# A change to a kernel

A Trainium2 kernel in Tile. Each change is traced through the code before it is run; then its result is given, and at the end why.

## The inputs

From the reference program:

~~~python
D_MODEL = 2048
BATCH = 1
SEQ = 512
DEPTH = 1
D_MIX = D_MODEL
SSM_WIDTH = D_MIX // 2
SSM_GROUP = 16
SSM_GROUPS = SSM_WIDTH // SSM_GROUP
SSM_STATE = 64
SSM_CHUNK = 128
DIFF_WIDTH = D_MIX // 4
DIFF_HEADS = 4
DIFF_HEAD_DIM = DIFF_WIDTH // (2 * DIFF_HEADS)
DIFF_V_DIM = 2 * DIFF_HEAD_DIM
XATTN_WIDTH = D_MIX - SSM_WIDTH - DIFF_WIDTH
XATTN_HEADS = 4
XATTN_HEAD_DIM = XATTN_WIDTH // XATTN_HEADS
MEM_TOKENS = 256
ROPE_THETA = 10000.0
Q_BLOCK = 128
NORM_EPS = 1e-6
MASK_VALUE = -1e30
_first_inputs = first_inputs
_narrow_inputs = first_inputs
DEPTH_2 = 2
CTX_LEN = 256
GRID_W = 64
D_MIX_2 = D_MODEL
HEAD_DIM = 128
ATTN_W = D_MIX_2 // 2
N_HEADS = ATTN_W // HEAD_DIM
N_KV_HEADS = 2
GQA_GROUP = N_HEADS // N_KV_HEADS
KV_W = N_KV_HEADS * HEAD_DIM
POOL_W = D_MIX_2 // 4
POOL_WINDOWS = (2, 4, 8, 16)
POOL_GROUPS = len(POOL_WINDOWS)
POOL_GC = POOL_W // POOL_GROUPS
FOURIER_W = D_MIX_2 - ATTN_W - POOL_W
FOURIER_GROUPS = 4
OFF_Q = 0
OFF_K = OFF_Q + ATTN_W
def setup_inputs(seed=0):
    out = dict(first_inputs(seed))
    for name, value in second_inputs(seed + 1).items():
        if name != "x":
            out[name + "_2"] = value
    return out
def setup_inputs(seed=0):
    import zlib
    import numpy as np
    out = dict(_drawn_inputs(seed))
    spreads = {}
    factors = {'b_glu': 4.925,
     'c_2': 8.0,
     'ctx_2': 8.0,
     'c_ctx_2': 8.0,
     'ada_w_2': 8.0,
     'ada_b_2': 53.067,
     'norm_g_2': 8.0,
     'w_in_2': 8.0,
     'q_norm_g_2': 64.0,
     'k_norm_g_2': 64.0,
     'pool_w_2': 8.0,
     'pool_scale_2': 8.0,
     'fourier_w_2': 8.0,
     'w_out_2': 8.0,
     'final_norm_g_2': 7.946}
    for name, (base, spread) in spreads.items():
        noise = np.random.default_rng([zlib.crc32(name.encode()), seed]).standard_normal(out[name].shape)
        drawn = base * np.exp(spread * noise) if base else spread * noise
        out[name] = __import__('jax').numpy.asarray(drawn.astype(out[name].dtype))
    for name, factor in factors.items():
        out[name] = (out[name] * factor).astype(out[name].dtype)
    return out
~~~

## The kernel

This version passes the check below. Parts that the changes do not touch are left out, as marked.

~~~python
import math
from contextlib import ExitStack
from types import SimpleNamespace
import numpy as np
import concourse.bass as bass
import concourse.tile as tile
from concourse import mybir
F32 = mybir.dt.float32
F32R = mybir.dt.float32r
I32 = mybir.dt.int32
AF = mybir.ActivationFunctionType
ALU = mybir.AluOpType
# ... lines 13 to 17 left out
N = 512
NC = 256
# ... lines 20 to 52 left out
def _shape_constants():
# ... lines 54 to 60 left out
    cs = np.zeros((128, 2, N), f32)
# ... lines 62 to 93 left out
def prepare(i):
# ... lines 95 to 122 left out
    sw = np.arange(128) ^ 32
    for l in range(2):
# ... lines 125 to 128 left out
        v[f"kgs{l}"] = i["k_norm_g_2"][l][sw][:, None]
# ... lines 130 to 139 left out
    o["vec"] = np.concatenate([np.asarray(v[n], f32).reshape(128, cc) for n, cc in VEC_COLS], 1)
    bc = np.zeros((8, 128, 4, 128), f32)
    for n, nm in enumerate(("ssm_b_re", "ssm_b_im", "ssm_c_re", "ssm_c_im")):
# ... lines 143 to 149 left out
        bc[:, :, n] = pad.reshape(8, 128, 128)
    o["ssm_bc"] = bc
    for nm in ("ident", "maskc", "axial", "dft_c", f"dft_n{N}", f"dft_n{NC}", "iota"):
# ... lines 153 to 158 left out
        self.slot = lambda k: k
# ... lines 160 to 176 left out
            self.b.count(self.name, op, a, kw)
        return issue
class Build:
# ... lines 180 to 185 stand in the diff
    def __init__(self, tc, I, out, dbg=None):
        self.tc, self.I, self.out = tc, I, out
        self.nc = SimpleNamespace(**{e: Engine(self, e) for e in self.COST})
# ... lines 189 to 194 stand in the diff
        self.stack = ExitStack()
        self.clock = 0.0
        self.bg = []
# ... lines 198 to 207 left out
    def t(self, pool, tag, shape, bufs=1, dt=F32):
        return pool.tile(list(shape), dt, tag=tag, name=self.nm(tag), bufs=bufs)
# ... lines 210 to 213 left out
    def mul(self, out, a, b, eng=None):
        self.tt(out, a, b, ALU.mult, eng)
    def add(self, out, a, b, eng=None):
        self.tt(out, a, b, ALU.add, eng)
    def sub(self, out, a, b, eng=None):
        self.tt(out, a, b, ALU.subtract, eng)
    def ts(self, out, a, s1, op0, s2=None, op1=None, eng=None):
        kw = {} if op1 is None else {"op1": op1}
# ... lines 222 to 224 left out
    def act(self, out, a, func, scale=1.0, bias=None, **kw):
        if bias is not None:
            kw["bias"] = bias
        self.nc.scalar.activation(out=out, in_=a, func=func, scale=scale, **kw)
    def load(self, out, in_):
        self.nc.sync.dma_start(out=out, in_=in_)
    def count(self, name, op, a, kw):
        aps = [x for x in (*a, *kw.values()) if hasattr(x, "tensor")]
        outs = [kw[k] for k in ("out", "accum_out") if kw.get(k) is not None] or [aps[0]]
        after = max([self.written.get(x.tensor.name, 0.0) for x in aps
                     if not any(x is o for o in outs)], default=0.0)
# ... lines 236 to 239 left out
        if name == "tensor":
# ... lines 241 to 244 left out
            self.clock = end = max(self.clock, after) + cost
        else:
            end = max(self.free[name], self.clock, after) + fixed + per * size
# ... lines 248 to 253 left out
    def mm(self, out, lhsT, rhs, start, stop):
        self.nc.tensor.matmul(out, lhsT, rhs, start=start, stop=stop)
    def tr(self, out, in_, ident=None):
        self.nc.tensor.transpose(out, in_, self.ident if ident is None else ident)
    def mm3(self, out, l, r, start, stop):
        self.mm(out, l[0], r[0], start, False)
        self.mm(out, l[0], r[1], False, False)
        self.mm(out, l[1], r[0], False, stop)
    def psum(self, tag, n, room):
        while len(self.live[tag]) >= room:
            yield 0
        pool = {"mm": self.pmm, "tp": self.ptp, "V": self.ps_, "pv": self.ppv}[tag]
        p = self.t(pool, tag, [128, n], bufs=room)
        self.live[tag].append(p.tensor.name)
# ... lines 268 to 273 stand in the diff
                l.remove(p.tensor.name)
    def vec(self, name, k=None):
        o, c = VOFF[name]
        if k is None:
            return self.vt[:, o:o + c]
        return self.vt[:, o + k:o + k + 1]
    def split(self, hi, lo, src, lo_eng=None):
        self.nc.scalar.copy(hi, src)
        self.sub(lo, src, hi.bitcast(F32), lo_eng)
    def g_split(self, r, src):
        self.nc.scalar.copy(r[0], src)
        yield
        self.sub(r[1], src, r[0].bitcast(F32))
    def conv(self, Hk, src, scale=None, bias=None):
        hi, lo = Hk
        if scale is not None:
            self.act(hi, src, AF.Copy, scale=scale)
            self.stt(lo, src, scale, hi.bitcast(F32), ALU.mult, ALU.subtract)
        elif bias is not None:
            self.act(hi, src, AF.Identity, bias=bias)
            self.stt(lo, src, bias, hi.bitcast(F32), ALU.add, ALU.subtract)
        else:
            self.split(hi, lo, src)
    def h_tile(self, k, n, H):
        if n == N:
            return (self.t(self.hp, f"hh{k}", [128, N], dt=F32R),
                    self.t(self.hp, f"hl{k}", [128, N], dt=F32R))
        j = k // 2
        if ("pair", j) not in H:
            H["pair", j] = (self.t(self.hp, f"hh{j}", [128, 2, NC], dt=F32R),
                            self.t(self.hp, f"hl{j}", [128, 2, NC], dt=F32R))
        hi, lo = H["pair", j]
        return hi[:, k % 2], lo[:, k % 2]
    def hl(self, pool, tag, n, bufs=1):
        return (self.t(pool, tag + "h", [128, n], bufs=bufs, dt=F32R),
                self.t(pool, tag + "l", [128, n], bufs=bufs, dt=F32R))
    def spawn(self, gen, now=True):
        f = Work(gen, self.cur.ready if self.cur.gen else 0.0)
        self.bg.append(f)
        if now:
            self.advance(f)
        return f
# ... lines 316 to 322 left out
    def advance(self, f):
        outer, self.cur = self.cur, f
        try:
            us = next(f.gen)
            f.paced = bool(us)
            f.wake = f.ready + self.SLACK if us is None else self.clock + us
        except StopIteration:
            self.bg[:] = [g for g in self.bg if g is not f]
        self.cur = outer
    def tick(self, us=0.0):
        self.clock += us
        assert self.clock < 1e4, "work beside the products waits for ever"
        for f in list(self.bg):
            if f.wake <= self.clock and not (f.paced and self.behind() > self.CALM):
                self.advance(f)
    def behind(self):
        return max(self.free[e] for e in ("vector", "scalar", "gpsimd")) - self.clock
    def calm(self):
        while self.behind() > self.LIMIT:
            yield 0
    def done(self, engine, n):
# ... lines 344 to 350 stand in the diff
    def join(self, *fs):
        while self.alive(fs):
            self.tick(0.7)
    def chain(self, gen, lane=0):
        self.lanes[lane].append(gen)
    def run_lane(self, lane):
        while self.lanes:
            if lane:
                yield from lane[0]
                lane.pop(0)
            else:
                yield 0
    def drain(self):
        while any(self.lanes):
            self.tick(0.7)
    def wplan(self, name, mts, order, n):
        for mt in mts:
            for ci in order:
                self.plan.append((name, mt, ci, n))
    def wload(self, i):
        name, mt, ci, n = self.plan[i]
        raw = self.t(self.wp, "raw", [128, 512], bufs=self.PD)
        self.load(raw, self.I[name][mt, ci])
        self.wraw.append(raw)
    def wsplit(self, i):
        n = self.plan[i][3]
        raw = self.wraw.pop(0)
        hi = self.t(self.wp, "whi", [128, 512], bufs=self.PF + 1, dt=F32R)
# ... lines 379 to 385 stand in the diff
        self.cur = outer
        self.wq.append((hi, lo))
    def wahead(self):
        while self.wl < min(self.wi + self.PD, len(self.plan)):
            self.wload(self.wl)
            self.wl += 1
        while self.ws < min(self.wi + self.PF, len(self.plan)):
            self.wsplit(self.ws)
            self.ws += 1
    def wget(self, key):
# ... lines 396 to 398 left out
        return self.wq.pop(0)
    def gemm(self, name, mt, H, n, order):
        while len(self.live["mm"]) > 1:
            self.tick(0.5)
        ps = self.t(self.pmm, "mm", [128, n], bufs=2)
        self.live["mm"].append(ps.tensor.name)
        ks = lambda a: [order[a] * 4 + kk for kk in range(4)] if a < len(order) else []
        H.need(ks(0) + ks(1))
        for a, ci in enumerate(order):
            hi, lo = self.wget((name, mt, ci, n))
            while lo.tensor.name not in self.written:
# ... lines 410 to 412 left out
            for kk in range(4):
                s = slice(kk * 128, kk * 128 + 128)
                self.mm3(ps, (hi[:, s], lo[:, s]), H[ci * 4 + kk],
# ... lines 416 to 438 left out
        ps = yield from self.g_tp()
# ... lines 440 to 454 left out
        ps = yield from self.g_tp()
# ... lines 456 to 458 left out
    def g_sumsq(self, tiles, n, pool, acc):
        for k, t in enumerate(tiles):
# ... lines 461 to 463 left out
            sq = self.t(pool, "sq", [128, n], bufs=2)
            self.act(sq, t, AF.Square)
            if k == len(tiles) - 1:
                return sq
            self.add(acc, acc, sq, self.either(n))
            yield n * 0.002
    def round_(self, out, a, s, off=0.0):
        self.ts(out, a, s, ALU.mult, off, ALU.add)
        self.ts(out, out, MAGIC, ALU.add, MAGIC, ALU.subtract)
    def g_expm1(self, pool, x, w):
        T = lambda tag: self.t(pool, tag, [128, w])
# ... lines 475 to 498 left out
    def build(self):
        nc, I = self.nc, self.I
# ... lines 501 to 505 left out
        self.ap = self.pool("adaw", bufs=1)
        self.pmm = self.pool("pmm", bufs=1, space=PSUM)
        self.dp = self.pool("dram", bufs=1, space=DRAM)
        self.plan, self.wq, self.wraw = [], [], []
# ... lines 510 to 522 stand in the diff
        self.wplan("w_glu", range(8), o2, N)
        self.wplan("w_out", range(16), o4r, N)
        mid = list(range(12, 20)) + list(range(28, 36))
        self.lseq = []
# ... lines 527 to 530 left out
        self.wplan("w2_in0", lkv + self.lseq, o4r, NC)
        self.wplan("w2_out0", range(16), o4r, NC)
        self.wplan("w2_in0", lkv + self.lseq, o4r, N)
        self.wplan("w2_out0", range(16), o4r, N)
        self.wplan("w2_in1", lkv, o4r, NC)
# ... lines 536 to 540 left out
        self.xc1d = self.t(self.dp, "xc1d", [16, 128, NC])
        self.gsd = self.t(self.dp, "gsd", [8, 128, N])
        with self.tc.manual_schedule():
            self.vt = self.t(self.cp, "vec", [128, NVEC])
            self.load(self.vt, I["vec"])
# ... lines 546 to 549 left out
            runners = [self.spawn(self.run_lane(lane)) for lane in self.lanes]
# ... lines 551 to 565 left out
    def ada(self):
# ... lines 567 to 570 left out
        def fetch():
            l, q, m = jobs.pop(0)
            ws.append(self.t(self.ap, "adaw", [128, 512], bufs=2))
            self.load(ws[-1], self.I[f"ada{l}"][m, q])
        fetch()
        for l, q, g in parts:
# ... lines 577 to 582 stand in the diff
            for v in range(2):
                th = self.t(self.ap, "adat", [128, 512])
                self.act(th, cb[v], AF.Tanh, scale=0.5)
                yield
                self.stt(cb[v], th, 1.0, cb[v], ALU.add, ALU.mult)
            for m in (range(32), range(32, 48))[g]:
                while self.ada_gap is None:
# ... lines 590 to 592 left out
                w = ws.pop(0)
                for v in range(1 if (l, g) == (1, 1) else 2):
                    out = av[:, v, m:m + 1]
                    nc.vector.tensor_tensor_reduce(
                        out=self.t(self.ap, "adat", [128, 512]), in0=w, in1=cb[v], scale=0.5,
                        scalar=out if q else self.vec(f"ada_b{l}", m),
                        op0=ALU.mult, op1=ALU.add, accum_out=out)
                self.ada_n += 1
                yield self.ada_gap or 5
# ... lines 602 to 606 left out
    def ada_until(self, name):
        gap, self.ada_gap = self.ada_gap, 0.1
        while not hasattr(self, name):
            self.tick(1.4)
        self.ada_gap = gap
    def g_transpose_v(self, pool, tag, vt, n, box, bufs=1):
# ... lines 613 to 616 left out
        ps = yield from self.g_tp()
# ... lines 618 to 622 left out
    def g_rope(self, tmp, src, n, cos, ssin, g=None, gs=None):
        nc = self.nc
        sw, a = tmp(), tmp()
        for j in range(4):
            d = 32 * (j ^ 1)
            nc.scalar.copy(sw[d:d + 32, :], src[32 * j:32 * j + 32, :])
        if g is None:
            self.mul(a, src, cos)
        else:
            self.stt(a, src, g, cos, ALU.mult, ALU.mult)
# ... lines 633 to 642 stand in the diff
        self.act(th, ps, AF.Tanh, scale=0.5)
        yield
        self.stt(th, th, 1.0, ps, ALU.add, ALU.mult)
        self.over(ps)
    def g_silu2b(self, s, th, ps, B):
# ... lines 648 to 650 left out
        self.act(th, s, AF.Tanh, scale=0.5)
        yield
        self.stt(s, th, 1.0, s, ALU.add, ALU.mult)
    def attn_out(self, pool, ptiles, vh, keys, q0s, n, tag="pt"):
        pv = yield from self.psum("pv", 512, self.pvb)
        todo = None
        for a in range(len(keys) + 1):
            nxt = None
            if a < len(keys):
# ... lines 660 to 666 left out
                r = self.hl(pool, tag, n, bufs=2)
                r = (r[0][:, :w], r[1][:, :w])
                self.nc.scalar.copy(r[0], tp[:, :w])
                nxt = (a, q0, r)
            if todo is not None:
# ... lines 672 to 674 left out
            if nxt is not None:
                yield
                self.sub(nxt[2][1], tp[:, :w], nxt[2][0].bitcast(F32))
# ... lines 678 to 681 left out
    def block1(self):
        nc, I = self.nc, self.I
# ... lines 684 to 707 left out
        def norm_m():
            sq = yield from self.g_sumsq(mt_, NC, mp, acc)
            B = yield from self.g_bcast([acc, sq], NC, D)
            yield
            nc.scalar.copy(Bm, B)
            self.over(B)
        def conv_x(Hk, k):
            g = self.vec("norm_pre", k)
            self.act(Hk[0], xt[k], AF.Copy, scale=g)
            self.stt(Hk[1], xt[k], g, Hk[0].bitcast(F32), ALU.mult, ALU.subtract)
        HX = Lazy(self, N, conv_x)
        def norm_x():
            for k in range(KT):
                xt.append(self.t(self.xp, f"mx{k}", [128, N]))
                self.load(xt[k], I["xT"][:, k])
                if k % 4 == 3:
                    yield 2
            sq = yield from self.g_sumsq(xt, N, mp, accx)
            B = yield from self.g_bcast([accx, sq], N, D)
            yield
            nc.scalar.copy(Bx, B)
# ... lines 729 to 731 left out
        def early_x():
            while len(xt) < KT:
# ... lines 734 to 738 left out
        def kv_evac(m, ps):
            vt = self.t(mp, "vt", [128, NC], bufs=8)
            nc.scalar.copy(vt, ps)
            self.over(ps)
            yield
            while self.alive([fm]):
                yield 0
            self.mul(vt, vt, Bm)
            if m < 4:
                kk = self.hl(kvp, f"mk{m}", NC)
# ... lines 749 to 751 left out
            else:
                yield from self.g_transpose_v(kvp, f"mv{m}", vt, NC, mv)
        fk = []
        fm = self.spawn(norm_m())
        fx = self.spawn(norm_x())
        fs = [self.spawn(early_x()), self.spawn(self.ssm_prepare(qp, mp), now=False)]
        for m, ps in self.gemms("w_kv", range(8), H, NC, o4):
            fk.append(self.spawn(kv_evac(m, ps)))
        self.join(fx, *fs, *fk)
        es_cx.close()
# ... lines 762 to 768 stand in the diff
        mask = self.t(ap, "maskc", [128, 128])
        self.load(mask, I["maskc"])
        maskr = self.t(ap, "maskr", [128, 128], dt=F32R)
        identr = self.t(ap, "identr", [128, 128], dt=F32R)
        nc.vector.tensor_copy(identr, self.ident)
        self.later(lambda: nc.vector.tensor_copy(maskr, mask), self.clock + 4)
        tmp = lambda: self.t(ap, "r_t", [128, N], bufs=4)
        def prep():
            while 7 not in H.H:
# ... lines 778 to 782 left out
        fprep = self.spawn(prep(), now=False)
        cur = {}
        self.passed = set()
        by0 = {self.b1(*a): a for a in self.seq0}
        def qx(h, ps):
            while h and ("m", h - 1) not in self.passed:
                yield 0
            q = self.hl(ap, "mq", N)
            M[12 + h] = self.t(self.xp, f"mx{12 + h}", [128, N])
# ... lines 792 to 797 left out
            self.chain(self.mem_attention(ap, h, q, mk[h], mv[h], M[12 + h]), 1)
        def vd(h, ps, box):
            while h > 1 and ("v", h - 2) not in self.passed:
# ... lines 801 to 805 left out
        def qk(kind, h, ps):
            back = {"qd": 1, "kd": 2}[kind]
            while not hasattr(self, "sin1") or (h >= back and ("d", h - back) not in self.passed):
                yield 0
            a = yield from self.g_rope(tmp, ps, N, self.cos1, self.sin1)
            r = self.hl(ap, kind, N, bufs=2 if kind == "kd" else 1)
            yield from self.g_split(r, a)
            yield
            cur[kind] = r
            if kind == "qd":
                M[8 + h] = self.t(self.xp, f"mx{8 + h}", [128, N])
                self.chain(self.diff_attention(ap, h, dict(cur), sub8, maskr, identr, M[8 + h]))
        def gx(h, ps):
            th = tmp()
            yield from self.g_silu2b(th, tmp(), ps, Bx)
            yield
            while ("mo", h) not in self.passed:
                yield 0
            self.mul(M[12 + h], M[12 + h], th, self.either(N))
        fs = []
        for m, ps in self.gemms("w_in", [self.b1(*a) for a in self.seq0], H, N, o4r):
            kind, h = by0[m]
            if kind == "vd":
                cur["vd"] = []
                g = vd(h, ps, cur["vd"])
            else:
                g = {"qx": qx, "gx": gx}.get(kind, lambda h, ps: qk(kind, h, ps))(h, ps)
            fs.append(self.spawn(g))
        self.join(*fs)
        self.drain()
        es_a.close()
# ... lines 837 to 844 stand in the diff
        self.load(self.iota, I["iota"])
        self.halfpi = self.t(sp_, "halfpi", [128, 1])
        nc.vector.memset(self.halfpi, math.pi / 2)
        self.mquart = self.t(sp_, "mquart", [128, 1])
        nc.vector.memset(self.mquart, -0.25)
# ... lines 850 to 856 stand in the diff
            y[i] = self.t(self.xp, f"mx{i}", [128, N])
            u32 = self.t(sp_, "u32", [128, 2, NC], bufs=2)
            self.mul(u32, ps.rearrange("p (n s) -> p s n", s=2),
                     self.Bx.rearrange("p (n s) -> p s n", s=2))
            self.over(ps)
            yield
            u = (self.t(sp_, "uh", [128, 2, NC], dt=F32R), self.t(sp_, "ul", [128, 2, NC], dt=F32R))
            yield from self.g_split(u, u32)
            yield
            up = [self.t(sp_, f"up{j}", [128, NC], bufs=2, dt=F32R) for j in range(4)]
            for j in range(4):
                for b in range(4):
                    self.load(up[j][32 * b:32 * b + 32].bitcast(F32),
                              u[b % 2][32 * j:32 * j + 32, b // 2].bitcast(F32))
# ... lines 871 to 890 stand in the diff
        es_s.close()
        es_q.close()
        for i in range(8):
            self.dbg("y_s", y[i], lambda d: d[i])
        for s in range(8, 16):
            self.dbg("mix1", M[s], lambda d: d[s])
        self.ada_gap = 2.4
# ... lines 898 to 900 left out
        HO = Lazy(self, N, lambda Hk, k: self.conv(Hk, y[k], scale=0.125) if k < 8
                  else self.conv(Hk, M[k], scale=0.5))
        HG.slot = HO.slot = lambda k: (k + 8) % 16
        hb = self.t(gp, "hb", [128, 8])
        self.ts(hb, self.vec("b_glu"), 0.5, ALU.mult)
        def glu(i, ps, g):
            th = self.t(gp, "gth", [128, N], bufs=2)
            self.act(th, ps, AF.Tanh, scale=0.5, bias=hb[:, i:i + 1])
            self.over(ps)
            yield
            self.stt(y[i], th, 1.0, g, ALU.add, ALU.mult)
            done[0] += 1
        def gates():
            for i in range(8):
                g = self.t(gp, "gsl", [128, N], bufs=3)
                self.load(g, self.gsd[i])
                yield
                self.mul(g, g, y[i], self.either(N))
                gl.append(g)
                while len(gl) > done[0] + 2:
# ... lines 921 to 924 left out
        gl, fs, done = [], [], [0]
        fs.append(self.spawn(gates(), now=False))
        HG.need(range(4))
        for i, ps in self.gemms("w_glu", range(8), HG, N, o2):
            while len(gl) <= i:
                self.tick(0.5)
            fs.append(self.spawn(glu(i, ps, gl[i])))
        self.join(*fs)
# ... lines 933 to 935 left out
    def gate_late(self, m, th):
        self.mul(m, m, th, self.nc.gpsimd)
        yield 0.1
    def ssm_prepare(self, keep, pool):
# ... lines 940 to 942 left out
        T = lambda tag: self.t(keep if tag in kept else pool, tag, [128, w])
# ... lines 944 to 947 left out
        mul, add, sub, ts, stt = self.mul, self.add, self.sub, self.ts, self.stt
        yield from self.g_expm1(pool, log_dt, w)
        dt = self.exp_last
        a, th = T("a"), T("th")
# ... lines 952 to 966 left out
        cc = [(-1.0) ** n / math.factorial(2 * n) for n in range(9)]
# ... lines 968 to 974 left out
        ts(c1, h2, cc[8], ALU.mult, cc[7], ALU.add)
        for n in range(6, -1, -1):
            mul(c1, c1, h2)
            ts(c1, c1, cc[n], ALU.add)
# ... lines 979 to 985 left out
        nr, ni, ar = T("nr"), T("ni"), T("ar")
# ... lines 987 to 989 left out
        ts(ar, nr, 1.0, ALU.add)
# ... lines 991 to 1003 left out
        sub(zi, t1, t2)
# ... lines 1005 to 1008 left out
        m2 = T("m2")
        mul(m2, mag, mag)
        g, g1, g2 = T("g"), T("g1"), T("g2")
        ts(g, r, 1.0 / math.pi, ALU.mult)
        ts(g1, g, 384.0, ALU.add, 384.0, ALU.subtract)
        sub(g2, g, g1)
        self.S = dict(ar=ar, ai=ni, mai=mai, zr=zr, mzi=mzi, m2=m2, g=g, g1=g1, g2=g2)
    def coef_next(self, pool, i):
# ... lines 1017 to 1023 stand in the diff
        P = nc.gpsimd
        def col(nm):
            return S[nm][:, 4 * i:4 * i + 4].unsqueeze(2).to_broadcast([128, 4, 32])
        def dot(out, a, xa, b, xb, op):
            t = self.t(pool, "cm", [128, 4, 32])
            mul(out, col(a), xa, P)
            mul(t, col(b), xb, P)
            self.tt(out, out, t, op, P)
        bb = self.t(pool, "bb", [128, 2, 4, 2, 2, 32], bufs=2)
        b0, b1 = [[bb[:, c, :, s, 0, :] for c in range(2)] for s in range(2)]
        dot(b1[0], "zr", br, "mzi", bi, ALU.add)
        dot(b1[1], "mzi", br, "zr", bi, ALU.subtract)
        yield
# ... lines 1037 to 1050 stand in the diff
            yield 0
        yield from self.calm()
        bb, cc = self.coef[i]
# ... lines 1054 to 1060 stand in the diff
            for n in range(2):
                for jj in range(4):
                    self.mm(kps[32 * jj:32 * jj + 32], bb[:, n, jj, 1, 0], cc[n][:, jj],
                            n == 0, n == 1)
            k0 = self.t(pool, "k0", [128, 32], bufs=2)
            nc.scalar.copy(k0, kps)
            self.k0[i] = k0
        yield
        self.sub(bt[1], tp[:, :256], bt[0].bitcast(F32))
        self.over(tp)
        yield
        self.bt[i, j] = bt
    def ssm_tables(self, pool, p):
        S = self.S
        yield from self.calm()
        kk, wv = self.t(pool, "tk", [128, 256]), self.t(pool, "tw", [128, 256])
        a1, a2 = self.t(pool, "ta", [128, 256], bufs=2), self.t(pool, "ta", [128, 256], bufs=2)
        cs = self.t(pool, "tcs", [128, 2, 256], bufs=2)
        self.round_(kk, self.iota, S["g"][:, p:p + 1], -0.125)
        self.stt(wv, self.iota, S["g1"][:, p:p + 1], kk, ALU.mult, ALU.subtract)
        self.stt(wv, self.iota, S["g2"][:, p:p + 1], wv, ALU.mult, ALU.add)
        yield
        self.act(a1, wv, AF.Abs)
        self.act(cs[:, 0], a1, AF.Sin, scale=-2.0 * math.pi, bias=self.halfpi)
        self.act(a2, wv, AF.Abs, bias=self.mquart)
        self.act(cs[:, 1], a2, AF.Sin, scale=-2.0 * math.pi, bias=self.halfpi)
# ... lines 1087 to 1097 stand in the diff
            p = 4 * i + j
            while (i, j) not in self.bt or p not in self.tables:
                yield 0
            yield from self.calm()
            bt, cs = self.bt.pop((i, j)), self.tables.pop(p)
            V = (yield from self.psum("V", 512, 2)).rearrange("p (c n) -> p c n", c=2)
            for c in range(2):
# ... lines 1105 to 1147 stand in the diff
                self.mm(yp[32 * j:32 * j + 32, 1, :], cc[n][:, j], xs[j][:, n, 1:], n == 0, n == 1)
        for n in range(2):
            for j in range(4):
                self.mm(yp[32 * j:32 * j + 32, 0, :], cc[2 + n][:, j], xs[j][:, n, :256],
                        n == 0, False)
# ... lines 1153 to 1165 stand in the diff
        yield from self.calm()
        self.ts(sq, sq, 0.044715, ALU.mult, 1.0, ALU.add)
        mul(sq, sq, y)
        yield
# ... lines 1170 to 1175 stand in the diff
        self.load(pi, self.I["pos"].to_broadcast([128, N]))
        hp = self.t(pool, "hp", [128, 2])
        nc.vector.memset(hp[:, 0:1], math.pi / 2)
# ... lines 1179 to 1200 left out
    def diff_lambda(self, pool):
# ... lines 1202 to 1205 left out
        ps = yield from self.g_tp()
        self.mm(ps[:, :2], self.ones, pr, True, True)
# ... lines 1208 to 1214 left out
        self.sub(nl, e[:, 1:2], e[:, 0:1])
        self.ts(nl, nl, -0.2, ALU.add)
        self.nlam = nl
    def mem_attention(self, pool, h, q, k, v, out):
# ... lines 1219 to 1221 left out
        for qp in range(2):
            yield from self.calm()
            S = (yield from self.psum("V", 512, 2)).rearrange("p (c n) -> p c n", c=2)
# ... lines 1225 to 1250 left out
    def diff_attention(self, pool, h, cur, sub8, maskr, identr, out):
# ... lines 1252 to 1256 left out
        for qt in range(4):
# ... lines 1258 to 1261 left out
            W = self.t(self.xp, f"mx{2 + qt}", [128, N])
            p1 = self.t(self.xp, f"mx{6 + qt % 2}", [128, N])
            Ss = []
            for c in range(2):
                S = (yield from self.psum("V", 512, 2))[:, :nk]
# ... lines 1267 to 1292 left out
        sq = self.t(pool, "r_t", [128, N], bufs=4)
# ... lines 1294 to 1301 left out
    def block2(self):
        nc, I = self.nc, self.I
# ... lines 1304 to 1308 left out
        self.ada_gap = 1.3
        X = [None] * 16
# ... lines 1311 to 1313 left out
        def ev(m, ps):
            X[m] = self.t(self.xp, f"mx{m}", [128, N])
            nc.vector.tensor_copy(X[m], ps)
            sq = acc if m == 0 else self.t(pp, "sq", [128, N], bufs=2)
# ... lines 1318 to 1323 left out
        fs, fc = [], None
        for m, ps in self.gemms("w_out", range(16), self.H, N, o4r):
# ... lines 1326 to 1330 left out
        self.ada_gap = 3.4
        HX = Lazy(self, N, lambda Hk, k: self.conv(Hk, X[k], bias=self.adav[0][:, 0, k:k + 1]))
        def post():
# ... lines 1334 to 1340 left out
            for k in range(16):
# ... lines 1342 to 1350 left out
                sq = acc if k == 0 else self.t(pp, "sq", [128, N], bufs=2)
# ... lines 1352 to 1372 left out
        self.ada_gap = 2.6
# ... lines 1374 to 1377 left out
        hc, X, fin, es_o = self.next_h
# ... lines 1379 to 1395 left out
    def ctx_rows(self, t, pool, src, l):
# ... lines 1397 to 1402 left out
        sq = yield from self.g_sumsq(t, NC, pool, acc)
# ... lines 1404 to 1412 left out
    def kv(self, l, n, H, order, kvp, tag, rope):
# ... lines 1414 to 1416 left out
        def kev(m, ps):
            r = self.hl(kvp, f"{tag}k{m}", n)
            sq = self.scr(n)
# ... lines 1420 to 1441 left out
        for m, ps in self.gemms(f"w2_in{l}", range(8, 12), H, n, order):
            self.kvf.append(self.spawn((kev if m < 10 else vev)(m, ps)))
        return ks, vs
    def q_evac(self, l, h, n, ps, pool, rope, start):
# ... lines 1446 to 1448 left out
        sq = self.scr(n)
# ... lines 1450 to 1466 left out
    def attention(self, l, h, n, pool, kv_c, kv_x, out, q, qs_):
# ... lines 1468 to 1470 left out
        W = NC + (N if kv_x else 0)
# ... lines 1472 to 1474 left out
        for qt in range(nb):
            yield from self.calm()
            S = self.t(self.ps_, "S", [128, 1024])[:, :W]
# ... lines 1478 to 1599 left out
    def layer(self, l, n, H, slots, stag, kvp, resd, before_mix):
        nc, I = self.nc, self.I
# ... lines 1602 to 1618 left out
        M = [None] * 16
# ... lines 1620 to 1622 left out
        fs, kf = [], list(self.kvf)
# ... lines 1624 to 1631 left out
        def gate(k, ps):
            th = self.scr(n)
# ... lines 1634 to 1639 left out
        for m, ps in self.gemms(wn, self.lseq, H, n, o4r):
# ... lines 1641 to 1664 left out
        xrs, fs, last = [], [], []
# ... lines 1666 to 1686 left out
        X = [None] * 16
# ... lines 1688 to 1691 left out
        def ev(m, ps):
# ... lines 1693 to 1696 left out
            sq = acc if m == 0 else self.t(ap, "sq", [128, N], bufs=2)
# ... lines 1698 to 1705 left out
        for m, ps in self.gemms(wo, range(16), HM, n, o4r):
# ... lines 1707 to 1713 left out
        def fin():
            B0 = yield from self.g_bcast([acc, last[0]], N, D)
            nc.scalar.copy(B, B0)
            self.over(B0)
            yield
            for k in list(range(8, 16)) + list(range(8)):
                self.stt(X[k], X[k], self.G1_0[:, k:k + 1], B, ALU.mult, ALU.mult)
                yield 0.7
# ... lines 1722 to 1752 left out
~~~

## The check

Each version is built for the chip and then run in the instruction-level simulator with its race detector on. The run must end, and the outputs must be finite and agree with the reference within bounds. A version can fail by a data race, a semaphore race, a deadlock, NaN or inf, wrong values, a read of memory that it has not written, or a refusal by the build. The simulator fills memory that was never written with NaN and refuses most reads of bytes that still belong to an earlier tile. Tile gives a tile its slot at its first write; tiles of one tag take their slots in the order in which the code first writes them, while other ready work may be reordered; a deadlock over slots is found when the kernel is built.

## Change 1, to the kernel above

~~~diff
--- before.py
+++ after.py
@@ -180,6 +180,8 @@
     COST = {"vector": (0.08, 0.00106), "scalar": (0.09, 0.00084), "gpsimd": (0.15, 0.0021),
             "sync": (0.1, 0.00125), "tensor": (0.0, 0.0)}
     SLACK = 0.1
+    WAIT = 0.009
+    BIAS = 0.3
     CALM, LIMIT = 1.6, 2.4
     PF = 2
     PD = 4
@@ -189,6 +191,7 @@
         self.free = dict.fromkeys(self.COST, 0.0)
         self.written = {}
         self.cur = Work()
+        self.inside = {}
         self.live = {"mm": [], "tp": [], "V": [], "pv": []}
         self.dbg_outs = dbg or {}
         self.n = 0
@@ -268,6 +271,12 @@
         return p
     def g_tp(self):
         return (yield from self.psum("tp", 512, self.tpb))
+    def enter(self, room, k=1):
+        while self.inside.get(room, 0) >= k:
+            yield 0
+        self.inside[room] = self.inside.get(room, 0) + 1
+    def leave(self, room):
+        self.inside[room] -= 1
     def over(self, p):
         for l in self.live.values():
             if p.tensor.name in l:
@@ -344,7 +353,7 @@
         fixed, per = self.COST[engine]
         return max(self.free[engine], self.clock) + fixed + per * n
     def either(self, n):
-        g = self.done("gpsimd", n) < self.done("vector", n)
+        g = self.done("gpsimd", n) < self.done("vector", n) + self.BIAS
         return self.nc.gpsimd if g else self.nc.vector
     def alive(self, fs):
         return any(f is g for f in fs for g in self.bg)
@@ -379,7 +388,8 @@
         lo = self.t(self.wp, "wlo", [128, 512], bufs=self.PF + 1, dt=F32R)
         outer, self.cur = self.cur, Work()
         self.nc.scalar.copy(hi, raw)
-        if self.done("vector", 512) < self.done("gpsimd", 512):
+        g = self.done("gpsimd", 512)
+        if g > self.clock + n * self.WAIT and self.done("vector", 512) < g:
             self.later(lambda: self.sub(lo, raw, hi.bitcast(F32)), self.cur.ready)
         else:
             self.sub(lo, raw, hi.bitcast(F32), self.nc.gpsimd)
@@ -510,13 +520,10 @@
         self.wi = self.ws = self.wl = 0
         o4, o4r, o2 = (0, 1, 2, 3), (2, 3, 0, 1), (0, 1)
         self.wplan("w_kv", range(8), o4, NC)
-        self.seq0 = []
-        for h in range(4):
-            self.seq0 += [("kd", h), ("vd", h), ("qd", h), ("qx", h)]
-        self.seq0 += [("gx", h) for h in range(4)]
-        self.seqA = []
-        for i in range(8):
-            self.seqA += [("u", i), ("gs", i)] + [("gd", i // 2)] * (i % 2)
+        seq = lambda t: [(w.rstrip("0123456789"), int(w[len(w.rstrip("0123456789")):]))
+                         for w in t.split()]
+        self.seq0 = seq("kd0 vd0 qd0 qx0 kd1 vd1 qd1 qx1 kd2 vd2 qd2 qx2 kd3 vd3 qd3 qx3 gx0 gx1")
+        self.seqA = seq("u0 gs0 u1 gs1 gd0 u2 gs2 u3 gs3 gd1 u4 gs4 u5 gs5 u6 gs6 u7 gs7 gd2 gd3 gx2 gx3")
         base = {"u": 0, "gs": 8, "qd": 16, "kd": 20, "vd": 24, "gd": 28, "qx": 32, "gx": 36}
         self.b1 = lambda k, i: base[k] + i
         self.wplan("w_in", [self.b1(*a) for a in self.seq0 + self.seqA], o4r, N)
@@ -577,6 +584,7 @@
             av = self.adav[l]
             cb = []
             for v, name in enumerate(("c", "c_ctx")):
+                yield
                 cb.append(self.t(self.ap, f"adac{v}", [128, 512]))
                 self.load(cb[v], self.I[name][:, q * 512:q * 512 + 512].to_broadcast([128, 512]))
             yield
@@ -633,10 +641,11 @@
         self.over(src)
         yield
         if g is None:
-            self.mul(sw, sw, ssin)
+            self.mul(sw, sw, ssin, self.either(512))
         else:
             self.stt(sw, sw, gs, ssin, ALU.mult, ALU.mult)
-        self.add(a, a, sw)
+        yield
+        self.add(a, a, sw, self.either(512))
         yield
         return a
     def g_silu2(self, th, ps):
@@ -762,7 +771,7 @@
         H = HX
         es_a = ExitStack()
         ap = self.pool("att1", es_a, bufs=1)
-        self.ada_gap, self.ada_n = 2.4, 0
+        self.ada_gap, self.ada_n = 2.0, 0
         M = {}
         sub8 = self.t(ap, "sub8", [128, 1])
         self.ts(sub8, self.vec("subln"), 0.8, ALU.mult)
@@ -837,8 +846,8 @@
         es.close()
         es_s = ExitStack()
         sp_ = self.pool("ssm", es_s, bufs=1)
-        self.ada_gap = None
-        self.coef, self.bt, self.k0, self.tables = {}, {}, {}, {}
+        self.ada_gap = 6
+        self.coef, self.bt, self.k0, self.tables, self.scanned = {}, {}, {}, {}, 0
         y, fs, sf = {}, [], []
         self.sf = sf
         self.iota = self.t(sp_, "iota", [128, 256])
@@ -850,7 +859,9 @@
         def coef0():
             yield from self.coef_next(sp_, 0)
             yield from self.coef_mats(sp_, 0, 0)
+            yield from self.coef_mats(sp_, 0, 1)
             yield from self.ssm_tables(sp_, 0)
+            yield from self.ssm_tables(sp_, 1)
         def u_(i, ps):
             while i > 1 and ("u", i - 2) not in self.passed:
                 yield 0
@@ -871,20 +882,25 @@
             yield
             self.chain(self.ssm_tile(sp_, i, u32, up, y[i]))
         def gs_(i, ps):
+            yield from self.enter("gate")
             th, t2 = [self.t(sp_, f"gth{n}", [128, N]) for n in range(2)]
             yield from self.g_silu2b(th, t2, ps, self.Bx)
             yield
             nc.sync.dma_start(out=self.gsd[i], in_=th)
-        def gd_(i, ps):
+            self.leave("gate")
+        def g_(i, ps):
+            yield from self.enter("gate")
             th, t2 = [self.t(sp_, f"gth{n}", [128, N]) for n in range(2)]
             yield from self.g_silu2b(th, t2, ps, self.Bx)
             yield
-            self.mul(M[8 + i], M[8 + i], th, self.either(N))
+            self.mul(M[i], M[i], th, self.either(N))
+            self.leave("gate")
         fs.append(self.spawn(coef0()))
         byk = {self.b1(*a): a for a in self.seqA}
         for m, ps in self.gemms("w_in", [self.b1(*a) for a in self.seqA], H, N, o4r):
             kind, i = byk[m]
-            fs.append(self.spawn({"u": u_, "gs": gs_, "gd": gd_}[kind](i, ps)))
+            fs.append(self.spawn(u_(i, ps) if kind == "u" else gs_(i, ps) if kind == "gs" else
+                                 g_(8 + i + 4 * (kind == "gx"), ps)))
         self.join(*fs)
         self.drain()
         self.join(*sf)
@@ -1017,7 +1033,7 @@
         nc = self.nc
         S = self.S
         mul, add, sub = self.mul, self.add, self.sub
-        bc = self.t(pool, "bc", [128, 4, 128], bufs=2)
+        bc = self.t(pool, "bc", [128, 4, 128])
         self.load(bc, self.I["ssm_bc"][i])
         yield
         br, bi, cr, ci = [bc[:, n, :].rearrange("p (j h) -> p j h", j=4) for n in range(4)]
@@ -1037,14 +1053,17 @@
         dot(b0[0], "ar", b1[0], "mai", b1[1], ALU.subtract)
         dot(b0[1], "ar", b1[1], "mai", b1[0], ALU.add)
         yield
-        cc = self.t(pool, "cc", [128, 2, 4, 32], bufs=2)
-        dot(cc[:, 0], "ar", cr, "ai", ci, ALU.subtract)
-        dot(cc[:, 1], "ar", ci, "ai", cr, ALU.add)
-        yield
         nc.scalar.copy(bb[:, :, :, :, 1, :].rearrange("p c j s h -> p (c j s) h"),
                        bb[:, :, :, :, 0, :].rearrange("p c j s h -> p (c j s) h"))
         yield
-        self.coef[i] = (bb, (cr, ci, cc[:, 0], cc[:, 1]))
+        while i > 1 and ("x", i - 2) not in self.passed:
+            yield 0
+        cc = self.t(pool, "cc", [128, 4, 4, 32], bufs=2)
+        dot(cc[:, 2], "ar", cr, "ai", ci, ALU.subtract)
+        dot(cc[:, 3], "ar", ci, "ai", cr, ALU.add)
+        nc.scalar.copy(cc[:, 0:2], bc[:, 2:4].rearrange("p n (j h) -> p n j h", j=4))
+        yield
+        self.coef[i] = (bb, [cc[:, n] for n in range(4)])
     def coef_mats(self, pool, i, j):
         nc = self.nc
         while i not in self.coef:
@@ -1054,7 +1073,7 @@
         tp = yield from self.g_tp()
         for c in range(2):
             self.tr(tp[:, c * 128:c * 128 + 128], bb[:, c, j].rearrange("p s x h -> p (s x h)"))
-        bt = self.hl(pool, "bt", 256, bufs=2)
+        bt = self.hl(pool, "bt", 256, bufs=3)
         nc.scalar.copy(bt[0], tp[:, :256])
         if j == 0:
             kps = tp[:, 256:288]
@@ -1087,11 +1106,7 @@
         yield
         self.tables[p] = cs
     def ssm_tile(self, pool, i, u32, up, y):
-        nc = self.nc
-        S = self.S
-        mul, add, sub = self.mul, self.add, self.sub
         xs = []
-        fin = None
         if i < 7:
             self.sf.append(self.spawn(self.coef_next(pool, i + 1)))
         for j in range(4):
@@ -1105,43 +1120,49 @@
                 b = slice(c * 128, c * 128 + 128)
                 self.mm(V[:, c, :], bt[0][:, b], up[j], True, False)
                 self.mm(V[:, c, :], bt[1][:, b], up[j], False, True)
-            if (i, j) != (7, 3):
-                self.sf.append(self.spawn(self.ssm_tables(pool, p + 1)))
-                self.sf.append(self.spawn(self.coef_mats(pool, i + (j + 1) // 4, (j + 1) % 4)))
-            cb = cs[:, 0:1].to_broadcast([128, 2, 256])
-            sb = cs[:, 1:2].to_broadcast([128, 2, 256])
-            m1 = self.t(pool, "m1", [128, 2, 256], bufs=2)
-            m2 = self.t(pool, "m2_", [128, 2, 256], bufs=2)
-            mul(m1, V, cb)
-            mul(m2, V, sb)
-            sub(m1[:, 0], m1[:, 0], m2[:, 1])
-            add(m1[:, 1], m1[:, 1], m2[:, 0])
-            z = self.t(pool, "z", [128, 2, 256])
-            mb = S["m2"][:, p:p + 1].to_broadcast([128, 256])
-            for c in range(2):
-                nc.vector.tensor_tensor_scan(out=z[:, c], data0=mb, data1=m1[:, c], initial=0.0,
-                                             op0=ALU.mult, op1=ALU.add)
-            self.over(V)
-            if fin is not None:
-                fin()
-            yield
-            r1 = self.t(pool, "m1", [128, 2, 256], bufs=2)
-            r2 = self.t(pool, "m2_", [128, 2, 256], bufs=2)
-            mul(r1, z, cb, nc.gpsimd)
-            mul(r2, z, sb, self.either(512))
-            x = self.t(pool, f"x{j}", [128, 2, 257], bufs=2 if j < 2 else 1)
-            nc.gpsimd.memset(x[:, :, 0:1], 0.0)
-            xs.append(x)
-            def fin(x=x, r1=r1, r2=r2):
-                add(x[:, 0, 1:], r1[:, 0], r2[:, 1])
-                sub(x[:, 1, 1:], r1[:, 1], r2[:, 0])
-        yield
-        fin()
-        self.sf.append(self.spawn(self.ssm_out(pool, i, u32, self.coef.pop(i)[1], xs, y)))
-    def ssm_out(self, pool, i, u32, cc, xs, y):
+            self.sf.append(self.spawn(self.ssm_scan(pool, i, j, V, cs, xs)))
+            if p < 30:
+                self.sf.append(self.spawn(self.coef_mats(pool, i + (j + 2) // 4, (j + 2) % 4)))
+        self.sf.append(self.spawn(self.ssm_out(pool, i, u32, xs, y)))
+    def ssm_scan(self, pool, i, j, V, cs, xs):
+        nc, mul, add, sub = self.nc, self.mul, self.add, self.sub
+        p = 4 * i + j
+        cb = cs[:, 0:1].to_broadcast([128, 2, 256])
+        sb = cs[:, 1:2].to_broadcast([128, 2, 256])
+        m1 = self.t(pool, "m1", [128, 2, 256], bufs=2)
+        m2 = self.t(pool, "m2_", [128, 2, 256], bufs=2)
+        mul(m1, V, cb)
+        mul(m2, V, sb)
+        self.over(V)
+        sub(m1[:, 0], m1[:, 0], m2[:, 1])
+        add(m1[:, 1], m1[:, 1], m2[:, 0])
+        z = self.t(pool, "z", [128, 2, 256])
+        mb = self.S["m2"][:, p:p + 1].to_broadcast([128, 256])
+        for c in range(2):
+            nc.vector.tensor_tensor_scan(out=z[:, c], data0=mb, data1=m1[:, c], initial=0.0,
+                                         op0=ALU.mult, op1=ALU.add)
+        yield
+        while self.scanned < p or (j > 1 and i and ("x", i - 1) not in self.passed):
+            yield 0
+        r1 = self.t(pool, "m1", [128, 2, 256], bufs=2)
+        r2 = self.t(pool, "m2_", [128, 2, 256], bufs=2)
+        mul(r1, z, cb, nc.gpsimd)
+        mul(r2, z, sb, self.either(512))
+        if p < 30:
+            self.sf.append(self.spawn(self.ssm_tables(pool, p + 2)))
+        x = self.t(pool, f"x{j}", [128, 2, 257], bufs=2 if j < 2 else 1)
+        nc.gpsimd.memset(x[:, :, 0:1], 0.0)
+        yield
+        add(x[:, 0, 1:], r1[:, 0], r2[:, 1])
+        sub(x[:, 1, 1:], r1[:, 1], r2[:, 0])
+        self.scanned += 1
+        yield
+        xs.append(x)
+    def ssm_out(self, pool, i, u32, xs, y):
         nc, mul = self.nc, self.mul
-        k0 = self.k0.pop(i)
-        yield
+        while len(xs) < 4:
+            yield 0
+        cc, k0 = self.coef.pop(i)[1], self.k0.pop(i)
         yp = (yield from self.psum("pv", 512, self.pvb)).rearrange("p (s n) -> p s n", s=2)
         for n in range(2):
             for j in range(4):
@@ -1153,13 +1174,14 @@
         for j in range(4):
             pr = slice(32 * j, 32 * j + 32)
             self.mm(yp[pr, 0, :], k0[pr, :], u32[pr, 0, :], False, True)
+        self.passed.add(("x", i))
         yield
         self.stt(y.rearrange("p (n s) -> p s n", s=2), u32, self.vec("ssm_d", i), yp, ALU.mult, ALU.add)
         self.over(yp)
         self.passed.add(("u", i))
         self.dbg("ssm", y, lambda d: d[i])
-        sq = self.t(pool, "gl", [128, N])
-        yield
+        yield from self.enter("gate")
+        sq = self.t(pool, "gth1", [128, N])
         yield from self.calm()
         self.act(sq, y, AF.Square)
         yield
@@ -1170,6 +1192,7 @@
         self.act(sq, sq, AF.Tanh, scale=GELU_C)
         yield
         self.stt(y, sq, 1.0, y, ALU.add, ALU.mult)
+        self.leave("gate")
     def rope_tables(self, pool):
         nc = self.nc
         pi = self.t(pool, "r_t", [128, N], dt=I32, bufs=4)
~~~

### Trace

1. Hunks in order.
- `WAIT`, `BIAS`, `inside`, `enter`/`leave`: constants and a host-side turn counter.
- `either`, `wsplit`: engine choice for SBUF work.
- `seq0`/`seqA`: `gx2 gx3` move into the second product run; the `gd` order changes.
- `ada`: one more `yield`. `g_rope`: `sw`, `a` may go to GpSimd. `ada_gap`: 2.0, later 6.
- `coef0`: primes two `bt` and two tables.
- `gs_`, `g_`, `ssm_out`: share `gth0`/`gth1` under "gate"; tag `gl` goes.
- `coef_next`: `bc` 2 to 1 slot; `cc` becomes [128,4,4,32] with copies of `cr`, `ci`. `bt`: 3 slots.
- `ssm_tile` split into `ssm_tile` and `ssm_scan`; `ssm_out` polls `xs`.

2. Space. `bc` loses 2048 bytes per partition and `gl` loses 2048. `cc` grows from 2×1024 to 2×2048, and the third `bt` pair adds 2×1024. The net is zero.

3. Engine legality. In `g_rope`, `sw`, `ssin` and `a` are SBUF; the PSUM operand `src` is released by `self.over(src)` before either flexible line. `wsplit` handles `raw`, `hi`, `lo`, all SBUF. `r1`, `r2` read `z`, SBUF. The muls that read `V` use the default engine as before, and `g_` multiplies `M[i]` by `th`, both SBUF. The Trainium skill's PSUM page bars GpSimd from PSUM; no new line gives it a PSUM operand.

4. Product order. `wplan` and `gemms` both use `seq0` and `seqA`. "gx2" parses to ("gx", 2), m = 38, and `g_(8 + 2 + 4)` gives M[14]; "gd0" gives M[8]. seqA has 8+8+4+2 = 22 products. Is M[14] finished, now that the wait on `("mo", h)` is gone? `self.drain()` before `es_a.close()` empties both lanes, including the memory attention. Closed by that line.

5. Gate. `gs_` enters, emits into `gth0`, `gth1`, issues the DMA and leaves; `ssm_out` enters only after `self.over(yp)`. Can a holder wait on a waiter? Holders meet only timed yields and `calm()`. A `gs_` waiter holds an "mm" bank, which no gate holder needs. No cycle.

6. `cc` and `k0`. With two slots, `cc(i)` overwrites `cc(i-2)`. `coef_next(i)` first polls `("x", i - 2) not in self.passed`, and `passed.add(("x", i))` stands after all `yp` products, the last readers of `cc` and `k0`. `k0(i)` is written only after `coef[i]` exists, hence after the same flag. Each `cc[n]` is [128,4,32] and `cc[n][:, j]` is [128,32]; `cc[:, 0:2]` is filled by `nc.scalar.copy` from a [128,2,4,32] view before `self.coef[i]` is published. All four planes are written before reading.

7. `bc` in one slot. Products no longer read `bc`, since `cr` and `ci` are copied. Could `coef_next(i+1)` load while `coef_next(i)` still polls for `("x", i-2)`? Tile i starts after step (i-1, 3), whose table is spawned by scan (i-1, 1), which needs scan (i-1, 0) complete. That lies after all scans of i-2, and `ssm_out(i-2)` then needs only `pv`. Once the flag is up, all remaining `bc` reads are emitted with no yield between. For i = 0 the margin is unclear. Were the order inverted, the load would need only the old tile's readers, and those do not depend on the new load.

8. Prefetch coverage. `coef0` makes p = 0, 1. Step p spawns `coef_mats` for p+2 while p < 30, last 31; (0,2) gives (1,0), (7,1) gives (7,3). Scan p spawns `ssm_tables(p + 2)` likewise. Each p is made once. Three `bt` slots hold p+1 and p+2 with one over.

9. `tcs`, two slots: table p+2 reuses that of p. The `r1`, `r2` lines that read `cs(p)` stand before the spawn. Closed there. `tk` and `tw` have one slot, and tables p+2 and p+3 may overlap if both sit in `calm`. The later `wv` then needs the earlier ACT reads, which need no slot of the later table.

10. `m1`, two slots, first trips: m1(0), m1(1), r1(0), r1(1), m1(2). m1(0) is read last by scan 0's `tensor_tensor_scan`, so r1(0) has a slot. r1(1) needs r1(0)'s adds or m1(1)'s scan; `scanned < p` places it after scan 0's adds. m1(2) waits for table 2, spawned after r1(0). `m2_` runs alike. No cycle.

11. `z`, one slot: the sharpest case. At p = 0, tables 0 and 1 and both `bt` already exist, so step 1 can emit scan 1's first part before scan 0's `mul(r1, z, cb, nc.gpsimd)`. Does z(1) then wait for something that waits for z(1)? z(1) needs r1(0), r2(0). They need z(0) and slots freed by m1(0), m2_(0), all earlier. There is no dependency cycle; other ready work may pass the stalled write. If strict queue order held and `either(512)` chose VectorE for r2(0), the write would stand ahead of it. By the cost figures, scan 1 puts about 2.6 us on VectorE, so GpSimd is favoured, though not certainly. From p = 2 on, table p+1 is spawned by scan p-1's second part and takes longer than that scan's adds, so the overlap fades.

12. `x` tiles. x2, x3 have one slot: scans with j > 1 poll `("x", i - 1)`. x0, x1 have two: scan (i, 0) follows scan (i-1, 2), which saw `("x", i - 2)`. `xs.append` follows the adds, and scans run in order of `scanned`, so `xs[j]` matches j.

13. Tail. `ssm_tile(7)` spawns `ssm_out` before its lane ends; `drain()` precedes `self.join(*sf)`, so every scan and output is in the list before `es_s.close()`. `coef.pop(i)` runs with four scans done, after `coef_mats(i, 3)` read it.

14. `ada_gap = 6` lets `ada` work beside the scan. Its tiles are in pool `adaw`, opened outside `es_s`. Lines around its counter are left out.

15. Weighing. The only remaining doubt is a slot deadlock on `z`, or less so on `bc` or `tw`, if emission order binds; the dependencies have no cycle. Riskiest new access: the early write of z(1), closed by r1(0), r2(0) depending only on z(0) and on slots from m1(0), m2_(0). The forecast is a pass, with deadlock as the alternative.

Verdict before the run: it passes the check (chance of passing: 66 in 100).

### Result

The version deadlocked.

~~~text
DeadlockException: Deadlock detected!
Tile z_1219_4675 (needed by I-4676, InstTensorScalarPtr from kernel.py::176) is waiting for a slot of tag 'z' of pool 'ssm' (bufs=1); all of that tag's slots are held by z_1212_4648.
If the tiles on a line above must be live at the same time, raise bufs= for their tag or give some of them another tag.
  line 1771, in kernel: with tile.TileContext(nc) as tc:
~~~

## Trying a fix

Step 11 found it: z_1219 is written by scan p+1's `tensor_tensor_scan` while z_1212's `r1`, `r2` are unwritten. The first half needs the `scanned` turn; a second `z` needs space. One-slot `tw` and `bc` share the slip (steps 7, 9), so each gets a turn.

~~~diff
--- before.py
+++ after.py
@@ -1034,4 +1034,5 @@
         S = self.S
         mul, add, sub = self.mul, self.add, self.sub
+        yield from self.enter("bc")
         bc = self.t(pool, "bc", [128, 4, 128])
         self.load(bc, self.I["ssm_bc"][i])
@@ -1063,4 +1064,5 @@
         dot(cc[:, 3], "ar", ci, "ai", cr, ALU.add)
         nc.scalar.copy(cc[:, 0:2], bc[:, 2:4].rearrange("p n (j h) -> p n j h", j=4))
+        self.leave("bc")
         yield
         self.coef[i] = (bb, [cc[:, n] for n in range(4)])
@@ -1093,4 +1095,5 @@
         S = self.S
         yield from self.calm()
+        yield from self.enter("table")
         kk, wv = self.t(pool, "tk", [128, 256]), self.t(pool, "tw", [128, 256])
         a1, a2 = self.t(pool, "ta", [128, 256], bufs=2), self.t(pool, "ta", [128, 256], bufs=2)
@@ -1104,4 +1107,5 @@
         self.act(a2, wv, AF.Abs, bias=self.mquart)
         self.act(cs[:, 1], a2, AF.Sin, scale=-2.0 * math.pi, bias=self.halfpi)
+        self.leave("table")
         yield
         self.tables[p] = cs
@@ -1128,4 +1132,6 @@
         nc, mul, add, sub = self.nc, self.mul, self.add, self.sub
         p = 4 * i + j
+        while self.scanned < p:
+            yield 0
         cb = cs[:, 0:1].to_broadcast([128, 2, 256])
         sb = cs[:, 1:2].to_broadcast([128, 2, 256])
~~~

Scan p+1 now writes `m1`, `m2_` and `z` only after scan p's reads and adds are emitted, and no SBUF is added. A waiting scan holds one of two `V` banks, which scan p does not need. The "bc" holder waits only for ("x", i-2), which needs no later coefficients; the "table" holder meets one timed yield. The remaining risk is a shifted order exposing a hazard in a left-out line or in another one-slot tag. Chance of passing: 82 in 100.

The patched version passed the check.

The run confirms that the patched version builds and passes; it was not run on a chip. It does not show which `z` step failed. The patch cures the fault but adds more order than needed: `m1`, `m2_` and `z` of scan p+1 wait for `self.scanned += 1`, after scan p's adds, though `z` needs only `r1` and `r2` emitted. That overlap is given up. No run tested the "table" and "bc" turns alone.

## Why change 1 failed

A one-slot tag is safe here when its holder's last reads are emitted before the next tile's first write. The old `ssm_tile` gave that order: it emitted `r1` and `r2` before its loop reached the next `z`. The split lost it, because the first part of a scan had no poll, while the second stands behind `self.scanned < p` and, for j > 1, behind `("x", i - 1)`.

For j = 2 the scan can sit until `ssm_out(i-1)` adds its flag. The table for j = 3 was spawned by scan (i, 1), which does not poll that flag, so scan (i, 3) can emit its `z` first. Steps 0 and 1 are exposed too, since `coef0` makes both tables.

The message names neither the step nor the instruction that keeps the holder's reads from being ordered; likely it is `r2`, sent by `either(512)` to VectorE behind the waiting scan.

On a chip. The build stops while the instructions are being ordered, so no program exists and nothing reaches a chip.

The trace in hindsight. Step 11 reached the exact place and closed it wrongly. It took "There is no dependency cycle" as sufficient and let "other ready work may pass the stalled write", though it named the VectorE order that would block.

Its sum of about 2.6 us for scan 1 is right, but it makes GpSimd likely only just after that work is issued. After a long poll the modelled VectorE backlog drains. With both engines idle, `r1` on GpSimd puts the end of a second 512-element mul there at about 2.45 us, against 0.62 + 0.3 for VectorE, so `either(512)` returns VectorE.

"From p = 2 on ... the overlap fades" is unsound too. It weighed the table only against the adds of the preceding scan. Step 12 quotes the j > 1 poll on `("x", i - 1)`, yet that delay was never carried back to `z`. Step 15's closing line therefore fails: `r1` and `r2` also need their turn in the emitted order.

To carry over. When a sequential loop is split into spawned generators, check for each tag whether the first write of the instance that reuses a slot can be emitted before the last read of the instance that holds it, counting every poll between them. If it can, an absent data cycle is not enough when those reads may queue behind the waiting write.
